# Kernel start-up: input and parameter loads split over two DMA queues, semaphore pre-charging moved later, and the first weight unit cut in halves

A Trainium2 kernel in raw Bass, reviewed for correctness before it was run.

## The reference

~~~python
import jax, jax.numpy as jnp
from jax import lax
import numpy as np
D_MODEL = 2048
BATCH = 1
SEQ = 256
DEPTH = 1
ATT_HEAD_DIM = 128
ATT_HEADS = D_MODEL // ATT_HEAD_DIM
ATT_KV_HEADS = ATT_HEADS // 4
ATT_GROUP = ATT_HEADS // ATT_KV_HEADS
WINDOW = 128
BLOCK = 128
ROPE_THETA = 10000.0
RWKV_HEAD_DIM = 64
RWKV_HEADS = D_MODEL // RWKV_HEAD_DIM
RWKV_DIM = RWKV_HEADS * RWKV_HEAD_DIM
DECAY_LORA = max(32, int(round(1.8 * D_MODEL ** 0.5 / 32)) * 32)
ICLR_LORA = max(32, int(round(1.8 * D_MODEL ** 0.5 / 32)) * 32)
GATE_LORA = max(32, int(round(0.6 * D_MODEL ** 0.8 / 32)) * 32)
D_FF = 4 * D_MODEL
NORM_EPS = 1e-6
GN_EPS = 64e-5
MASK_VALUE = -1e30
Q_COLS = ATT_HEADS * ATT_HEAD_DIM
KV_COLS = ATT_KV_HEADS * ATT_HEAD_DIM
SHIFT_SIZES = [RWKV_DIM, RWKV_DIM, RWKV_DIM, DECAY_LORA, DECAY_LORA, ICLR_LORA, ICLR_LORA, GATE_LORA]
SHIFT_COLS = sum(SHIFT_SIZES)
IN_SIZES = [Q_COLS, KV_COLS, KV_COLS, SHIFT_COLS, D_MODEL, D_MODEL]
IN_COLS = sum(IN_SIZES)
kernel_name = 'hybrid_swa_rwkv7_sandwich_block'
def _split(t, sizes):
    idx = [int(i) for i in np.cumsum(sizes)[:-1]]
    return jnp.split(t, idx, axis=-1)
def rms_norm(x, gain):
    x32 = x.astype(jnp.float32)
    y = x32 * lax.rsqrt(jnp.mean(x32 * x32, axis=-1, keepdims=True) + NORM_EPS)
    return (y * gain.astype(jnp.float32)).astype(x.dtype)
def rope_tables(T):
    pos = jnp.arange(T, dtype=jnp.float32)
    inv_freq = ROPE_THETA ** (-jnp.arange(0, ATT_HEAD_DIM, 2, dtype=jnp.float32) / ATT_HEAD_DIM)
    ang = pos[:, None] * inv_freq[None, :]
    return jnp.cos(ang), jnp.sin(ang)
def apply_rope(x, cos, sin):
    x1, x2 = jnp.split(x.astype(jnp.float32), 2, axis=-1)
    return jnp.concatenate([x1 * cos - x2 * sin, x2 * cos + x1 * sin], axis=-1).astype(x.dtype)
def banded_gqa_attention(q, k, v, sink):
    B, T = q.shape[0], q.shape[1]
    nb = T // BLOCK
    qb = q.reshape(B, nb, BLOCK, ATT_KV_HEADS, ATT_GROUP, ATT_HEAD_DIM)
    def windows(t):
        tp = jnp.pad(t, ((0, 0), (BLOCK, BLOCK), (0, 0), (0, 0)))
        tp = tp.reshape(B, nb + 2, BLOCK, ATT_KV_HEADS, ATT_HEAD_DIM)
        return jnp.concatenate([tp[:, :-2], tp[:, 1:-1], tp[:, 2:]], axis=2)
    kw, vw = windows(k), windows(v)
    scale = ATT_HEAD_DIM ** -0.5
    s = jnp.einsum('bnqkgd,bnskd->bnkgqs', qb, kw, preferred_element_type=jnp.float32) * scale
    qi = jnp.arange(BLOCK)[:, None]
    sj = jnp.arange(3 * BLOCK)[None, :]
    in_window = jnp.abs(sj - BLOCK - qi) <= WINDOW
    kpos = jnp.arange(nb)[:, None] * BLOCK - BLOCK + jnp.arange(3 * BLOCK)[None, :]
    in_range = (kpos >= 0) & (kpos < T)
    valid = in_window[None, :, :] & in_range[:, None, :]
    s = jnp.where(valid[None, :, None, None], s, MASK_VALUE)
    sink_col = jnp.broadcast_to(
        sink.astype(jnp.float32).reshape(ATT_KV_HEADS, ATT_GROUP)[None, None, :, :, None, None],
        s.shape[:-1] + (1,))
    p = jax.nn.softmax(jnp.concatenate([s, sink_col], axis=-1), axis=-1)[..., :-1]
    o = jnp.einsum('bnkgqs,bnskd->bnqkgd', p.astype(vw.dtype), vw, preferred_element_type=jnp.float32)
    return o.reshape(B, T, ATT_HEADS * ATT_HEAD_DIM)
def centred_token_shift(c, mu):
    prev = jnp.pad(c[:, :-1], ((0, 0), (1, 0), (0, 0)))
    nxt = jnp.pad(c[:, 1:], ((0, 0), (0, 1), (0, 0)))
    return c + mu * (0.5 * (prev + nxt) - c)
def wkv7_scan(r, decay, k, v, a_vec, b_vec, reverse):
    B = r.shape[0]
    xs = tuple(jnp.moveaxis(t, 1, 0) for t in (r, decay, k, v, a_vec, b_vec))
    S0 = jnp.zeros((B, RWKV_HEADS, RWKV_HEAD_DIM, RWKV_HEAD_DIM), jnp.float32)
    def step(S, inp):
        r_t, w_t, k_t, v_t, a_t, b_t = inp
        sa = jnp.einsum('bhij,bhj->bhi', S, a_t)
        S = S * w_t[:, :, None, :] + sa[..., None] * b_t[:, :, None, :] + v_t[..., None] * k_t[:, :, None, :]
        y = jnp.einsum('bhij,bhj->bhi', S, r_t)
        return S, y
    _, ys = lax.scan(step, S0, xs, reverse=reverse)
    return jnp.moveaxis(ys, 0, 1)
def rwkv7_direction(r, k, v, kk, wd, ad, w0, w_up, a0, a_up, k_a, reverse):
    B, T = r.shape[0], r.shape[1]
    heads = lambda t: t.reshape(B, T, RWKV_HEADS, RWKV_HEAD_DIM)
    w_log = -jax.nn.softplus(-(w0.astype(jnp.float32) + jnp.tanh(wd) @ w_up.astype(jnp.float32))) - 0.5
    decay = jnp.exp(-jnp.exp(w_log))
    a = jax.nn.sigmoid(a0.astype(jnp.float32) + ad @ a_up.astype(jnp.float32))
    k_mod = k * (1.0 + (a - 1.0) * k_a.astype(jnp.float32))
    y = wkv7_scan(heads(r), heads(decay), heads(k_mod), heads(v), -kk, kk * heads(a), reverse)
    return y, k_mod
def rwkv7_bidirectional(cols, mu, w0_fwd, w_up_fwd, w0_bwd, w_up_bwd, a0_fwd, a_up_fwd,
                        a0_bwd, a_up_bwd, g_up, k_k, k_a, r_k, ln_x_gain, ln_x_bias):
    c = centred_token_shift(cols.astype(jnp.float32), mu.astype(jnp.float32))
    r, k, v, wd_f, wd_b, ad_f, ad_b, gd = _split(c, SHIFT_SIZES)
    B, T = r.shape[0], r.shape[1]
    heads = lambda t: t.reshape(B, T, RWKV_HEADS, RWKV_HEAD_DIM)
    kk = heads(k * k_k.astype(jnp.float32))
    kk = kk / jnp.maximum(jnp.sqrt(jnp.sum(kk * kk, axis=-1, keepdims=True)), 1e-12)
    y_f, k_f = rwkv7_direction(r, k, v, kk, wd_f, ad_f, w0_fwd, w_up_fwd, a0_fwd, a_up_fwd, k_a, False)
    y_b, k_b = rwkv7_direction(r, k, v, kk, wd_b, ad_b, w0_bwd, w_up_bwd, a0_bwd, a_up_bwd, k_a, True)
    y = y_f + y_b
    mean = jnp.mean(y, axis=-1, keepdims=True)
    var = jnp.mean(jnp.square(y - mean), axis=-1, keepdims=True)
    y = ((y - mean) * lax.rsqrt(var + GN_EPS)).reshape(B, T, RWKV_DIM)
    y = y * ln_x_gain.astype(jnp.float32) + ln_x_bias.astype(jnp.float32)
    k_bonus = heads(0.5 * (k_f + k_b))
    r_k_h = r_k.astype(jnp.float32).reshape(RWKV_HEADS, RWKV_HEAD_DIM)
    bonus = jnp.sum(heads(r) * k_bonus * r_k_h, axis=-1, keepdims=True) * heads(v)
    g = jax.nn.sigmoid(gd) @ g_up.astype(jnp.float32)
    return (y + bonus.reshape(B, T, RWKV_DIM)) * g
def setup_inputs(seed: int = 0) -> dict:
    key = jax.random.key(seed)
    ks = jax.random.split(key, 26)
    f32 = jnp.float32
    nrm = lambda k, shape, scale: scale * jax.random.normal(k, shape, f32)
    gain = lambda k: 1.0 + 0.05 * jax.random.normal(k, (DEPTH, D_MODEL), f32)
    return {
        'x': jax.random.normal(ks[0], (BATCH, SEQ, D_MODEL), f32),
        'norm_pre_mix': gain(ks[1]),
        'w_in': nrm(ks[2], (DEPTH, D_MODEL, IN_COLS), D_MODEL ** -0.5),
        'mu_shift': jax.random.uniform(ks[3], (DEPTH, SHIFT_COLS), f32),
        'attn_sink': nrm(ks[4], (DEPTH, ATT_HEADS), 0.5),
        'w0_fwd': jax.random.uniform(ks[5], (DEPTH, RWKV_DIM), f32, -4.0, 0.5),
        'w_up_fwd': nrm(ks[6], (DEPTH, DECAY_LORA, RWKV_DIM), 0.1),
        'w0_bwd': jax.random.uniform(ks[7], (DEPTH, RWKV_DIM), f32, -4.0, 0.5),
        'w_up_bwd': nrm(ks[8], (DEPTH, DECAY_LORA, RWKV_DIM), 0.1),
        'a0_fwd': nrm(ks[9], (DEPTH, RWKV_DIM), 0.1),
        'a_up_fwd': nrm(ks[10], (DEPTH, ICLR_LORA, RWKV_DIM), 0.1),
        'a0_bwd': nrm(ks[11], (DEPTH, RWKV_DIM), 0.1),
        'a_up_bwd': nrm(ks[12], (DEPTH, ICLR_LORA, RWKV_DIM), 0.1),
        'g_up': nrm(ks[13], (DEPTH, GATE_LORA, RWKV_DIM), GATE_LORA ** -0.5),
        'k_k': 0.85 + nrm(ks[14], (DEPTH, RWKV_DIM), 0.05),
        'k_a': 1.0 + nrm(ks[15], (DEPTH, RWKV_DIM), 0.05),
        'r_k': nrm(ks[16], (DEPTH, RWKV_DIM), 0.1),
        'ln_x_gain': gain(ks[17]),
        'ln_x_bias': nrm(ks[18], (DEPTH, RWKV_DIM), 0.01),
        'w_out': nrm(ks[19], (DEPTH, D_MODEL, D_MODEL), D_MODEL ** -0.5),
        'norm_post_mix': gain(ks[20]),
        'norm_pre_ffn': gain(ks[21]),
        'w_ffn_up': nrm(ks[22], (DEPTH, D_MODEL, D_FF), D_MODEL ** -0.5),
        'w_ffn_down': nrm(ks[23], (DEPTH, D_FF, D_MODEL), D_FF ** -0.5),
        'norm_post_ffn': gain(ks[24]),
    }
def reference(x, norm_pre_mix, w_in, mu_shift, attn_sink, w0_fwd, w_up_fwd, w0_bwd, w_up_bwd,
              a0_fwd, a_up_fwd, a0_bwd, a_up_bwd, g_up, k_k, k_a, r_k, ln_x_gain, ln_x_bias,
              w_out, norm_post_mix, norm_pre_ffn, w_ffn_up, w_ffn_down, norm_post_ffn):
    B, T, _ = x.shape
    cos, sin = rope_tables(T)
    h = x
    for l in range(DEPTH):
        xn = rms_norm(h, norm_pre_mix[l])
        cols = xn @ w_in[l]
        q, k, v, rw_cols, gate_attn, gate_rwkv = _split(cols, IN_SIZES)
        q = apply_rope(q.reshape(B, T, ATT_KV_HEADS, ATT_GROUP, ATT_HEAD_DIM),
                       cos[None, :, None, None, :], sin[None, :, None, None, :])
        k = apply_rope(k.reshape(B, T, ATT_KV_HEADS, ATT_HEAD_DIM),
                       cos[None, :, None, :], sin[None, :, None, :])
        v = v.reshape(B, T, ATT_KV_HEADS, ATT_HEAD_DIM)
        o_attn = banded_gqa_attention(q, k, v, attn_sink[l])
        o_rwkv = rwkv7_bidirectional(rw_cols, mu_shift[l], w0_fwd[l], w_up_fwd[l], w0_bwd[l],
                                     w_up_bwd[l], a0_fwd[l], a_up_fwd[l], a0_bwd[l], a_up_bwd[l],
                                     g_up[l], k_k[l], k_a[l], r_k[l], ln_x_gain[l], ln_x_bias[l])
        merged = (jax.nn.sigmoid(gate_attn.astype(jnp.float32)) * o_attn
                  + jax.nn.sigmoid(gate_rwkv.astype(jnp.float32)) * o_rwkv)
        mix = merged.astype(x.dtype) @ w_out[l]
        h = h + rms_norm(mix, norm_post_mix[l])
        hn = rms_norm(h, norm_pre_ffn[l])
        ff = jnp.square(jax.nn.relu(hn @ w_ffn_up[l])) @ w_ffn_down[l]
        h = h + rms_norm(ff, norm_post_ffn[l])
    return h
_drawn_inputs = setup_inputs
def setup_inputs(seed=0):
    import zlib
    import numpy as np
    out = dict(_drawn_inputs(seed))
    spreads = {}
    factors = {'attn_sink': 8.0, 'a0_fwd': 2.713, 'a0_bwd': 2.847, 'k_k': 3.049, 'ln_x_bias': 8.0}
    for name, (base, spread) in spreads.items():
        noise = np.random.default_rng([zlib.crc32(name.encode()), seed]).standard_normal(out[name].shape)
        drawn = base * np.exp(spread * noise) if base else spread * noise
        out[name] = __import__('jax').numpy.asarray(drawn.astype(out[name].dtype))
    for name, factor in factors.items():
        out[name] = (out[name] * factor).astype(out[name].dtype)
    return out
~~~

## The kernel before

This version passed the check below.

Parts that the change does not touch are left out, as marked.

~~~python
from contextlib import ExitStack
import numpy as np
import concourse.bass as bass
from concourse import mybir
D = 2048
T = 256
P = 128
KT = D // P
HD = 128
KVH = 4
GRP = 4
PAIRS = D // P
DL = 96
GL = 256
FF = 4 * D
EPS = 1e-6
GN_EPS = 64e-5
DECAY_E = float(np.exp(-0.5))
P0SCALE = 2.0 ** 56
LV = 7
Q0, K0, V0 = 0, D, D + 512
SH0 = D + 1024
# ... lines 23 to 26 left out
C_ID, C_GM, C_CENT, C_HALF, C_SEL = 0, 128, 640, 768, 896
C_SM = C_SEL + 2
C_END = C_SM + P
CA_COS, CA_SIN, CA_MASK, CA_END = 0, 256, 512, 1024
PARAMS_A = ["mu_shift", "w0_fwd", "w0_bwd", "a0_fwd", "a0_bwd"]
PARAMS_B = ["k_k", "k_a", "r_k", "ln_x_gain", "ln_x_bias", "norm_pre_mix", "norm_pre_ffn"]
# ... lines 33 to 75 left out
def block_kernel(nc, I, cst_d, csa_d, lm_d, out_d):
    f32, f32r, i32 = mybir.dt.float32, mybir.dt.float32r, mybir.dt.int32
    ACT, ALU, AX = mybir.ActivationFunctionType, mybir.AluOpType, mybir.AxisListType
    w_in, w_out, w_up, w_dn = I["w_in"][0], I["w_out"][0], I["w_ffn_up"][0], I["w_ffn_down"][0]
    ctx = ExitStack()
    with ctx:
        nbuf = [0]
        def sb(name, shape, dt=f32, stack=ctx):
            return stack.enter_context(nc.sbuf_tensor(name, shape, dt))
        def sig(name, per=1):
            return Sig(ctx.enter_context(nc.semaphore(name)), per)
# ... lines 87 to 100 left out
        PB = [ctx.enter_context(nc.psum_tensor(f"bank{b}", [P, 512], f32)) for b in range(8)]
# ... lines 102 to 110 left out
        att = ExitStack()
        xtok = sb("xtok", [P, 2, D], stack=att)
        csa = sb("csa", [P, CA_END], stack=att)
        prow = sb("prow", [P, 3, P], stack=att)
        tokA = sb("tokA", [P, 2, T], stack=att)
        tokB = sb("tokB", [P, 2, T], stack=att)
# ... lines 117 to 122 left out
        prT = sb("prT", [P, 2, T], stack=att)
        sinkb = sb("sinkb", [P, 16], stack=att)
        sm = sb("sm", [P, 16], stack=att)
        att.close()
        rw = ExitStack()
        G = sb("G", [P, 4, 2, 4, P], stack=rw)
        CT = [sb(f"CT{c}", [P, 2, P], f32r, stack=rw) for c in range(2)]
        W = [sb(f"W{c}", [P, 2, P], f32r, stack=rw) for c in range(2)]
        TS = [sb(f"TS{c}", [P, 2, P], f32r, stack=rw) for c in range(2)]
        Dm = sb("Dm", [P, 2, 4, P], f32r, stack=rw)
        DT = sb("DT", [P, 2, 4, P], f32r, stack=rw)
# ... lines 134 to 149 left out
        AR = [sb(f"AR{d}", [P, 2, T], stack=rw) for d in range(2)]
# ... lines 151 to 163 left out
        KB = sb("KB", [P, 4, P], stack=rw)
        rhs = sb("rhs", [P, 4, 64], f32r, stack=rw)
        U = sb("U", [P, 2, 4, 64], stack=rw)
        Sm = sb("Sm", [P, 2, P], stack=rw)
        st = sb("st", [P, 8], stack=rw)
        ysb = sb("ysb", [P, T], stack=rw)
        yc = sb("yc", [P, T], stack=rw)
        ysq = sb("ysq", [P, T], stack=rw)
        bon = sb("bon", [P, T], stack=rw)
        AS = sb("AS", [P, 2, 2, P], stack=rw)
        pl = sb("pl", [P, 2], stack=rw)
        rw.close()
        mixers.close()
        ffn = ExitStack()
        acc = sb("acc", [P, 2, D], stack=ffn)
        hres = sb("hres", [P, 2, D], stack=ffn)
        gain = sb("gain", [P, D], stack=ffn)
        sb("ahead_of_ft", [P, 72], stack=ffn)
        ft = sb("ft", [P, 8, 2, T], f32r, stack=ffn)
        fa = sb("fa", [P, 2, T], stack=ffn)
        fs = sb("fs", [P, 2, T], stack=ffn)
        junk = sb("junk", [P, 8, 512], stack=ffn)
        fin = sb("fin", [P, 2, 512], stack=ffn)
        ffn.close()
        raw_full = [sig(f"raw_full{s}") for s in range(4)]
        w_hi, w_lo, w_used, d_evac = sig("w_hi"), sig("w_lo"), sig("w_used"), sig("d_evac")
        s = {}
        for name, per in dict(
            ld_x=1, ld_c=1, ld_c2=1, ld_p=1, n_sq=8, n_st=2, n_pow=1, x_n=2, x_tp=1, x_hi=1, x_lo=1, prm_ms=1,
            prm_tp=1, prm_ev=1, exp_ms=1,
            k_r1=1, k_r=1, v_tp=1, v_tok=1, q_r1=4, q_r=4, sc=4, sc_m=4, mx=4, mx2=4, neg=4,
            ex=4, esink=4, den=4, rden=4, prn=4, p_tp=4, p_T=4, pv=4, o_ev=4,
            ga_m=4, lo_nb=1, lo_df=1, lo_sh=1, lo_act=1, lo_fin=1, drv=1, zr=1, d_cp=4,
            up_ld=1, sh_nb=1, sh_df=1, shifted=1, gate_t=1, sqd=1, ss=1, ssm=1, rs=1, rrep=1, rbc=1, nkk=1, gg=2,
            kAB=1, rkd=1, lw=1, la=1, lg=1, tws=1, decs=2, tas=1, gups=1, scan=2, inv=2, ar=2, tt=2, bhs=2, km1=2, km2=2,
            khs=2, kbs=1, t2=1, vtp=1, vts=1, gram=4, gmask=8, dt0=2, d0p=2, d0=2, ctm=12, wmm=12, wev=12,
            ddm=10, dtm=12, tse=10, dup=10, dtup=12, kbtp=1, kbs2=1, rhsm=2, rhsc=2, um=2, ue=2, resm=2, rese=2, dum=2, due=2,
            smm=1, sme=1, ym=1, ye=1, ysqs=1, var=1, vars=1, vpow=1, vrep=1, vbc=1, bonm=1, bonv=1, asc=1, plc=1,
            y1=1, y2=1, y3=1, y4=1, y5=1,
            mg_hi=1, mg_lo=1, mg_last=1, x_free=1, part=1, p_ev=1, p_add=1, o_pl=1, o_cp=1, ld_h=1, ld_g=1, m_h=1,
            h_n=2, h_tp=1, h_hi=1, h_lo=1, up_re=8, up_ad=8, up_sq=8, up_hi=8, up_lo=8, dn_acc=4, f_g=1, f_last=1, f_o=1, ld_g2=1, done=1,
        ).items():
            s[name] = sig(name, per)
        CHARGED = [w_lo, d_evac] + [s[n] for n in (
            "k_r1", "q_r1", "k_r", "q_r", "v_tp", "sc", "sc_m", "esink", "p_tp", "p_T", "o_ev", "ga_m", "lg", "y5", "due", "dum", "gg", "vars",
            "ye", "rese", "y1", "ym", "y3", "sme", "asc", "kbtp", "gate_t", "shifted", "up_sq", "up_ad", "dn_acc", "o_cp")]
        for x in CHARGED:
            x.base = 1
        U_ATT, U_GA, U_RW0, U_LO, U_RW = 0, 24, 40, 44, 46
        U_OUT = U_RW + 4 * PAIRS
        U_FF = U_OUT + 16
        EARLY = 2
        STEPS = ((2, 2), (2, 2), (2, 3), (3, 2), (3, 2), (1, 2))
        FCH = 8
        IDLE = 40
# ... lines 219 to 225 left out
            return 16 * ((u_static - U_GA) // 4 + 1) + (16 * U_GA // 3 if u_static % 4 < 3 else 0)
        OUT = [(n, kc) for n in range(4) for kc in range(3)] + [(n, 3) for n in range(4)]
        def out_banks(n, kc):
            if n == 1 and kc == 3:
                return [PB[2], PB[7]]
            first = 0 if n < 2 else 2 * n - 1
            return PB[first:first + 2]
        def kept(b, n):
            return acc[:, b, 512 * n:512 * n + 512]
        block = ctx.enter_context(nc.Block())
        @block.sync
        def _(sp):
            def load(u_static, u_count, src, n=P, style="B"):
                slot = u_static % 4
                first_gates = isinstance(u_count, int) and u_count < U_GA + 4
                sp.wait_ge(w_lo.sem, w_lo.n(u_count - (2 if first_gates else 3)))
                if style == "B":
                    dst = raw[:, slot, :].rearrange("p (k c) -> p k c", k=KT)[:, :, 0:n]
                else:
                    dst = raw[:, slot, :].rearrange("p (k c) -> p k c", k=4)
                sp.dma_start(dst, src).then_inc(raw_full[slot].sem, 16)
            def cols(c, n=P):
                return w_in[:, bass.ds(c, n)].rearrange("(k p) c -> p k c", p=P)
            for b in range(2):
                sp.dma_start(xtok[:, b, :], I["x"][0][P * b:P * b + P, :]).then_inc(s["ld_x"].sem, 16)
            sp.dma_start(cst[:], cst_d).then_inc(s["ld_c"].sem, 16)
            for x in CHARGED:
                sp.sem_inc(x.sem, 1)
            for j in range(3):
                c = (K0, V0, Q0)[j]
                sp.dma_start(raw[:, j, :].rearrange("p (k c) -> p k c", k=KT), w_in[:, c:c + P].rearrange("(k p) c -> p k c", p=P))\
                    .then_inc(raw_full[j].sem, 16)
            sp.dma_start(csa[:], csa_d).then_inc(s["ld_c2"].sem, 16)
            sp.dma_start(lmk[:], lm_d).then_inc(s["ld_c2"].sem, 16)
            def attention_load(j, g, u, slot):
                c = (K0 + P * g, V0 + P * g)[j] if j < 2 else Q0 + P * (j - 2) + 4 * P * g
                sp.wait_ge(w_lo.sem, w_lo.n(u - 2))
                sp.dma_start(raw[:, slot, :].rearrange("p (k c) -> p k c", k=KT), cols(c)).then_inc(raw_full[slot].sem, 16)
            with sp.Fori(0, KVH - 1, 1) as i:
                for j in (3, 4, 5):
                    attention_load(j, i, 6 * i + j, j % 3)
                for j in (0, 1, 2):
                    attention_load(j, i + 1, 6 * i + 6 + j, j % 3)
            for j in (3, 4, 5):
                attention_load(j, KVH - 1, 6 * (KVH - 1) + j, j % 3)
            for j in range(4):
                load(U_GA + j, U_GA + j, cols(GA0 + P * j))
            with sp.Fori(0, 3, 1) as i:
                for j in range(4):
                    load(U_GA + j, 4 * i + 4 + U_GA + j, cols(GA0 + P * j + 4 * P + 4 * P * i))
            for j, c0 in enumerate((RK0, R0, RV0, GR0)):
                load(U_RW0 + j, U_RW0 + j, cols(c0))
            lora = [(LO0 + DL * j, DL) for j in range(4)] + [(LO0 + 4 * DL + P * j, P) for j in range(2)]
            for j, (c, n) in enumerate(lora):
                load(U_LO + j, U_LO + j, w_in[:, c:c + n].rearrange("(k p) c -> p k c", p=P), n)
            def pair_units(i):
                for j, c0 in enumerate((RK0, R0, RV0, GR0)):
                    load(U_RW + j, 4 * i + U_RW + j, cols(c0 + P * i))
            def pair_ups(i):
                if not isinstance(i, int) or i > 0:
                    sp.wait_ge(s["lg"].sem, s["lg"].before(i))
                for j, name in enumerate(("w_up_fwd", "w_up_bwd", "a_up_fwd", "a_up_bwd")):
                    sp.dma_start(upw[0:DL, j, :], I[name][0][:, bass.ds(P * i, P)]).then_inc(s["up_ld"].sem, 16)
                sp.dma_start(upg[:], I["g_up"][0][:, bass.ds(P * i, P)].rearrange("(k p) c -> p k c", p=P)).then_inc(s["up_ld"].sem, 16)
            sp.wait_ge(s["ga_m"].sem, s["ga_m"].n(16))
            sp.wait_ge(s["o_ev"].sem, s["o_ev"].n(16))
            pair_ups(0)
            pair_units(1)
            with sp.Fori(0, PAIRS - 2, 1) as i:
                pair_units(i + 2)
                pair_ups(i + 1)
            pair_ups(PAIRS - 1)
            for j, (n, kc) in enumerate(OUT):
                load(U_OUT + j, U_OUT + j, w_out[kc * 512:(kc + 1) * 512, 512 * n:512 * n + 512].rearrange("(k p) c -> p k c", p=P), style="A")
            with sp.Fori(0, FCH, 1) as i:
                for j in range(8):
                    load(U_FF + j, 16 * i + U_FF + j, w_up[:, bass.ds(P * j + 1024 * i, P)].rearrange("(k p) c -> p k c", p=P))
                for j in range(8):
                    nblk, kc = j // 2, j % 2
                    load(U_FF + 8 + j, 16 * i + U_FF + 8 + j,
                         w_dn[bass.ds(512 * kc + 1024 * i, 512), 512 * nblk:512 * nblk + 512].rearrange("(k p) c -> p k c", p=P), style="A")
            sp.wait_ge(s["m_h"].sem, s["m_h"].n(8))
            sp.dma_start(gain[:], I["norm_post_ffn"].partition_broadcast(P)[:, 0, :]).then_inc(s["ld_g2"].sem, 16)
            for b in range(2):
                for half in range(2):
                    sp.wait_ge(s["f_o"].sem, s["f_o"].n(2 * b + half + 1))
                    hs = slice(1024 * half, 1024 * half + 1024)
                    sp.dma_start(out_d[0][b * P:(b + 1) * P, hs], acc[:, b, hs]).then_inc(s["done"].sem, 16)
            sp.wait_ge(s["done"].sem, s["done"].n(64))
        @block.scalar
        def _(act):
            A = nc.scalar
            def cut_hi(u_static, u, half=None):
                if half == 1:
                    A.activation(whi[:, u_static % 2, 1024:], raw[:, u_static % 4, 1024:], ACT.Copy).then_inc(w_hi.sem, 1)
                    return
                slot = u_static % 4
                step = u - u_static
                act.wait_ge(raw_full[slot].sem, raw_full[slot].n(raw_count(u_static) + step * 4))
                if u_static >= 2:
                    act.wait_ge(w_used.sem, w_used.n(u - 1))
                if half is None:
                    A.activation(whi[:, u_static % 2, :], raw[:, slot, :], ACT.Copy).then_inc(w_hi.sem, 2)
                else:
                    A.activation(whi[:, u_static % 2, 0:1024], raw[:, slot, 0:1024], ACT.Copy).then_inc(w_hi.sem, 1)
            act.wait_ge(s["prm_ms"].sem, s["prm_ms"].n(1))
            mu = I["mu_shift"][0]
            for slot, names in ((0, PARAMS_A), (1, PARAMS_B)):
                row = 0
                for name in names:
                    v = mu[0:3 * D] if name == "mu_shift" else I[name][0]
                    n = v.shape[0] // P
                    act.dma_start(prow[row:row + n, slot, :], v.rearrange("(t c) -> t c", c=P)).then_inc(s["ld_p"].sem, 16)
                    row += n
            act.dma_start(prow[0:4, 2, 0:DL], mu[3 * D:3 * D + 4 * DL].rearrange("(t c) -> t c", c=DL)).then_inc(s["ld_p"].sem, 16)
            act.dma_start(prow[4:6, 2, :], mu[3 * D + 4 * DL:].rearrange("(t c) -> t c", c=P)).then_inc(s["ld_p"].sem, 16)
            act.dma_start(sinkb[:], I["attn_sink"].partition_broadcast(P)[:, 0, :]).then_inc(s["ld_p"].sem, 16)
            squares_out = mrg[:].rearrange("p k t -> p (k t)")
            act.wait_ge(s["ld_x"].sem, s["ld_x"].n(32))
            for b in range(2):
                for q in range(4):
                    c = 4 * b + q
                    A.activation(squares_out[:, 512 * c:512 * c + 512], xtok[:, b, 512 * q:512 * q + 512], ACT.Square,
                                 accum_out=small[:, c:c + 1]).then_inc(s["n_sq"].sem, 1)
            def hi_parts(turned, hi, banks, col, k0=0, k1=KT):
                for k in range(k0, k1):
                    act.wait_ge(s[turned].sem, k // 2 + 1)
                    A.activation(xT[:, k, 0, :], banks[(k // 2) % 4][:, T * (k % 2):T * (k % 2) + T], ACT.Copy,
                                 scale=pB[:, col + k:col + k + 1]).then_inc(s[hi].sem, 1)
            def cut_attention(u_static, i=0):
                slot = u_static % 3 if u_static < U_GA else u_static % 4
                act.wait_ge(raw_full[slot].sem, raw_full[slot].n(raw_count(u_static) + 32 * i))
                if u_static >= 2:
                    act.wait_ge(w_used.sem, w_used.n(u_static + 6 * i - 1))
                A.activation(whi[:, u_static % 2, :], raw[:, slot, :], ACT.Copy).then_inc(w_hi.sem, 2)
            def evacuate(j, g, u_static, u):
                act.wait_ge(w_used.sem, w_used.n(u + 1))
                bank = PB[u_static % 2]
                if j == 1:
                    act.wait_ge(s["v_tp"].sem, s["v_tp"].before(g))
                    A.activation(vf[:], bank[:, 0:T], ACT.Copy).then_inc(d_evac.sem, 1)
                    return
                if j == 0:
                    act.wait_ge(s["q_r1"].sem, s["q_r1"].before(g))
                else:
# ... lines 371 to 390 left out
                for qb in range(2):
                    x = A.activation(prb[:, h % 2, qb, :], scm[:, qb, :], ACT.Exp, bias=sm[:, 6 + qb:7 + qb],
                                     scale=float(HD) ** -0.5, accum_out=sm[:, 8 + qb:9 + qb])
                x.then_inc(s["ex"].sem, 1)
                A.activation(sm[:, 10:12], sm[:, 4:6], ACT.Exp).then_inc(s["esink"].sem, 1)
            def step(j, g, hg, u_static, i=0):
                u = u_static + 6 * i
                if g is None:
                    gate_tanh(j, 0)
                else:
                    evacuate(j, g, u_static, u)
                h = (j + 1) % 6
                if hg is not None and h < 4:
                    output(hg, h)
                h = (j + 2) % 6
                if hg is not None and h < 4:
                    turned(hg, h)
                if j == 2 and g is not None:
                    act.wait_ge(s["v_tp"].sem, s["v_tp"].at(g))
                    A.activation(vtok[:].rearrange("p a b -> p (a b)"), PB[2][:, 0:T], ACT.Copy).then_inc(s["v_tok"].sem, 1)
                cut_attention(u_static + 2, i)
                h = (j + 3) % 6
                if hg is not None and h < 4:
                    exponentials(hg, h)
            cut_attention(0)
            act.wait_ge(s["prm_ev"].sem, s["prm_ev"].n(3))
            hi_parts("x_tp", "x_hi", PB[2:6], 80, 0, 8)
            cut_attention(1)
            hi_parts("x_tp", "x_hi", PB[2:6], 80, 8, KT)
            for j in (0, 1, 2):
                step(j, 0, None, j)
            with act.Fori(0, KVH - 1, 1) as i:
                for j in (3, 4, 5):
                    step(j, i, i, j, i)
                for j in (0, 1, 2):
                    step(j, i + 1, i, 6 + j, i)
            for j in (3, 4, 5):
                step(j, KVH - 1, KVH - 1, 18 + j)
            for j in (0, 1, 2):
                step(j, None, KVH - 1, U_GA + j)
            gate_tanh(3, 0)
            cut_hi(U_GA + 5, U_GA + 5)
            with act.Fori(0, 3, 1) as i:
                for j in range(4):
                    gate_tanh(j, i + 1)
                    cut_hi(U_GA + j + 2, 4 * i + 4 + U_GA + j + 2)
            act.wait_ge(s["zr"].sem, s["zr"].n(7))
            act.wait_ge(s["drv"].sem, s["drv"].n(6))
            def dense(j, i):
# ... lines 440 to 445 left out
                else:
                    act.wait_ge(s["gate_t"].sem, s["gate_t"].before(i))
                slot = (1, 0, 2, 3)[j]
                A.activation(raw4[:, slot, 1:T + 1], PB[u_static % 2][:, 0:T], ACT.Copy).then_inc(s["d_cp"].sem, 1)
            def cut_pair(j, i, half=None):
                if i is not None:
                    u_static, u = pair_unit(j, i)
                    cut_hi(u_static + 2, u + 2, half)
            def decays(n):
                act.wait_ge(s["kbtp"].sem, s["kbtp"].before(n))
# ... lines 456 to 470 left out
            def low_rank(j):
# ... lines 472 to 479 left out
                A.activation(raw4[0:n, 0, 1:T + 1], PB[u % 2][0:n, 0:T], ACT.Copy).then_inc(d_evac.sem, 1)
                cut_hi(u + 2, u + 2)
                if j == 4:
                    rates(0)
# ... lines 484 to 618 left out
            pair(PAIRS - 1, None, PAIRS, PAIRS + 1)
            cut_hi(U_OUT + 8, U_OUT + 8)
            act.wait_ge(s["y5"].sem, s["y5"].n(16))
            merged_hi(15, 16)
            act.dma_start(gain[:], I["norm_post_mix"].partition_broadcast(P)[:, 0, :]).then_inc(s["ld_g"].sem, 16)
            act.dma_start(hres[:], I["x"][0].rearrange("(b p) c -> p b c", p=P)).then_inc(s["ld_h"].sem, 16)
            cut_hi(U_OUT + 9, U_OUT + 9)
            for b in range(2):
                keep_part(1, b)
            for u in range(U_OUT + 10, U_OUT + 14):
                cut_hi(u, u)
            def squares_of(n):
                for b in range(2):
# ... lines 632 to 637 left out
                    A.activation(junk[:, 2 * n + b, :], src, ACT.Square, accum_out=small[:, 16 + 4 * b + n:17 + 4 * b + n])\
                        .then_inc(s["n_sq"].sem, 1)
            for n in range(3):
                cut_hi(U_OUT + 14 + n, U_OUT + 14 + n)
                squares_of(n)
            squares_of(3)
            cut_hi(U_FF + 1, U_FF + 1)
            def sumsq(src, norm, b, q):
                col = 16 * norm + 4 * b + q
                A.activation(junk[:, 4 * b + q, :], src[:, b, 512 * q:512 * q + 512], ACT.Square, accum_out=small[:, col:col + 1])\
                    .then_inc(s["n_sq"].sem, 1)
            act.wait_ge(s["n_sq"].sem, s["n_sq"].before(2))
            for b in range(2):
                for q in range(4):
# ... lines 652 to 655 left out
            def cut_first(u_static, u):
                slot = u_static % 4
                act.wait_ge(raw_full[slot].sem, raw_full[slot].n(raw_count(u_static) + (u - u_static) * 4))
                act.wait_ge(w_used.sem, w_used.n(u - 1))
                A.activation(whi[:, u_static % 2, 0:1024], raw[:, slot, 0:1024], ACT.Copy).then_inc(w_hi.sem, 1)
            def chunk(i, last):
                for j in range(16):
# ... lines 663 to 672 left out
                    if not (last and j >= 14):
                        cut_hi(u + 2, 16 * i + u + 2, 1)
                    if last and j in (11, 13, 15):
                        n = (j - 11) // 2
# ... lines 677 to 686 left out
        def _(dve):
            V = nc.vector
            def cut_lo(u_static, u, half=None):
                dve.wait_ge(w_hi.sem, w_hi.n(2 * u + (1 if half == 0 else 2)))
                part = {None: slice(0, 2048), 0: slice(0, 1024), 1: slice(1024, 2048), 2: slice(1024, 1536), 3: slice(1536, 2048)}[half]
                x = V.tensor_tensor(wlo[:, u_static % 2, part], raw[:, u_static % 4, part], whi[:, u_static % 2, part].bitcast(f32),
                                    ALU.subtract)
                if half not in (0, 2):
                    x.then_inc(w_lo.sem, 1)
            def rstd(col, norm, eps=EPS):
                dve.wait_ge(s["n_sq"].sem, s["n_sq"].at(norm))
                V.tensor_reduce(small[:, col + 8:col + 10], small[:, col:col + 8].rearrange("p (b q) -> p b q", b=2), AX.X, ALU.add)\
                    .then_inc(s["n_st"].sem, 1)
                dve.wait_ge(s["n_st"].sem, s["n_st"].at(norm, 1))
                V.tensor_scalar(small[:, col + 10:col + 12], small[:, col + 8:col + 10], 1.0 / D, eps, ALU.mult, ALU.add)\
                    .then_inc(s["n_st"].sem, 1)
            V.memset(prow[:], 0.0).then_inc(s["prm_ms"].sem, 1)
            V.memset(epsh[:], -0.5).then_inc(s["exp_ms"].sem, 1)
            rstd(0, 0)
            dve.wait_ge(s["prm_tp"].sem, s["prm_tp"].n(3))
            V.tensor_copy(pA[:], PB[7][:, 0:112]).then_inc(s["prm_ev"].sem, 1)
            V.tensor_copy(pB[:], PB[7][:, 128:240]).then_inc(s["prm_ev"].sem, 1)
            V.tensor_copy(muL[:], PB[7][:, 256:262]).then_inc(s["prm_ev"].sem, 1)
            dve.wait_ge(s["prm_ev"].sem, s["prm_ev"].n(3))
            def diagonals(norm, col, name):
                dve.wait_ge(s["n_pow"].sem, s["n_pow"].at(norm))
                for b in range(2):
                    V.tensor_scalar(diag[:, b, :], ident, small[:, col + 12 + b:col + 13 + b], None, ALU.mult).then_inc(s[name].sem, 1)
            def lo_parts(hi, lo, banks, col, k0=0, k1=KT):
                for k in range(k0, k1):
                    if k % 2 == 0:
                        dve.wait_ge(s[hi].sem, k + 2)
                    V.scalar_tensor_tensor(xT[:, k, 1, :], banks[(k // 2) % 4][:, T * (k % 2):T * (k % 2) + T], pB[:, col + k:col + k + 1],
                                           xT[:, k, 0, :].bitcast(f32), ALU.mult, ALU.subtract).then_inc(s[lo].sem, 1)
            diagonals(0, 0, "x_n")
            cut_lo(0, 0)
            lo_parts("x_hi", "x_lo", PB[2:6], 80, 0, 8)
            cut_lo(1, 1)
            lo_parts("x_hi", "x_lo", PB[2:6], 80, 8, KT)
            dve.wait_ge(s["ld_c2"].sem, s["ld_c2"].n(32))
            cos, sin = csa[:, CA_COS:CA_COS + T], csa[:, CA_SIN:CA_SIN + T]
            wmask = csa[:, CA_MASK:CA_MASK + 2 * T]
            def rotate(j, g):
                r1, r2 = (s["k_r1"], s["k_r"]) if j == 0 else (s["q_r1"], s["q_r"])
                m = 1 if j == 0 else j - 1
                dst = kr[:] if j == 0 else qr[:, j % 2, :]
                if j == 0:
                    dve.wait_ge(s["q_r"].sem, s["q_r"].before(g))
                else:
                    dve.wait_ge(s["k_r"].sem, s["k_r"].at(g))
                    dve.wait_ge(s["q_r"].sem, s["q_r"].at(g, j - 2))
                V.tensor_tensor(tokB[:, 0, :], tokA[:, 0, :], cos, ALU.mult)
                V.tensor_tensor(tokB[:, 1, :], tokA[:, 1, :], sin, ALU.mult).then_inc(r1.sem, 1)
                dve.wait_ge(r1.sem, r1.at(g, m))
                if j == 0:
                    dve.wait_ge(s["sc"].sem, s["sc"].before(g))
                elif j >= 4:
                    dve.wait_ge(s["sc"].sem, s["sc"].at(g, j - 3))
                V.tensor_tensor(dst, tokB[:, 0, :], tokB[:, 1, :], ALU.add).then_inc(r2.sem, 1)
            def gate_product(j, i):
# ... lines 747 to 750 left out
            def maxima(g, h):
# ... lines 752 to 756 left out
                dve.wait_ge(s["mx"].sem, s["mx"].at(g, h + 1))
                sink = sinkb[:, bass.ds(4 * g + h, 1)]
                V.tensor_scalar(sm[:, 2:4], sm[:, 0:2], float(HD) ** -0.5, sink, ALU.mult, ALU.max).then_inc(s["mx2"].sem, 1)
                dve.wait_ge(s["mx2"].sem, s["mx2"].at(g, h + 1))
                V.tensor_scalar(sm[:, 6:8], sm[:, 2:4], -1.0, None, ALU.mult)
                V.tensor_scalar(sm[:, 4:6], sm[:, 2:4], -1.0, sink, ALU.mult, ALU.add).then_inc(s["neg"].sem, 1)
            def normalise(g, h):
# ... lines 764 to 771 left out
                x.then_inc(s["prn"].sem, 1)
            def cut_attention(u_static, i=0):
                slot = u_static % 3 if u_static < U_GA else u_static % 4
                dve.wait_ge(w_hi.sem, w_hi.n(2 * (u_static + 6 * i) + 2))
                V.tensor_tensor(wlo[:, u_static % 2, :], raw[:, slot, :], whi[:, u_static % 2, :].bitcast(f32), ALU.subtract)\
                    .then_inc(w_lo.sem, 1)
            def step(j, g, hg, u_static, i=0):
# ... lines 779 to 784 left out
                elif j != 1:
                    dve.wait_ge(d_evac.sem, d_evac.n(u + 1))
                    rotate(j, g)
                cut_attention(u_static + 2, i)
                if hg is not None and h < 4:
                    normalise(hg, h)
# ... lines 791 to 801 left out
            gate_product(3, 0)
            cut_lo(U_GA + 5, U_GA + 5)
            with dve.Fori(0, 3, 1) as i:
                for j in range(4):
                    gate_product(j, i + 1)
                    cut_lo(U_GA + j + 2, 4 * i + 4 + U_GA + j + 2)
            dve.wait_ge(s["ga_m"].sem, s["ga_m"].n(16))
            dve.wait_ge(s["zr"].sem, s["zr"].n(7))
            dve.wait_ge(s["drv"].sem, s["drv"].n(6))
            def low_rank(j):
# ... lines 812 to 819 left out
                V.scalar_tensor_tensor(dst, yc[0:n, :], muL[0:n, j:j + 1], raw4[0:n, 0, 1:T + 1], ALU.mult, ALU.add).then_inc(s["lo_sh"].sem, 1)
                cut_lo(u + 2, u + 2)
            def cut_pair(j, i, half=None):
                if i is not None:
                    u_static, u = pair_unit(j, i)
                    cut_lo(u_static + 2, u + 2, half)
            def dense(j, i):
                if isinstance(i, int) and i >= PAIRS:
                    return
                u_static, u = pair_unit(j, i)
                dve.wait_ge(s["d_cp"].sem, s["d_cp"].at(i, j + 1))
                row = raw4[:, (1, 0, 2, 3)[j], 1:T + 1]
                V.tensor_tensor(row, row, PB[u_static % 2][:, T:2 * T], ALU.add).then_inc(d_evac.sem, 1)
            blocks = lambda t: t.rearrange("p (a b) -> p a b", a=2)
            r, k, v = sh[:, 0, :], sh[:, 1, :], sh[:, 2, :]
# ... lines 835 to 956 left out
            def pair(i, n, d1, d2):
                w = lambda name, k=None: dve.wait_ge(s[name].sem, s[name].at(i, k))
                nx = Prep(n) if n is not None else None
                for l in range(1, LV):
                    for d in range(2):
                        nn = 2 * (l - 1) + d + 1
                        w("dtm", nn)
                        if l < LV - 1:
                            w("tse", nn)
                        half = woven(DT, l, 2 * d, 2)
                        inc(V.tensor_tensor(half, half.bitcast(f32), in_blocks(PB[6 if d == 0 else 7][:, 0:T], l), ALU.add), "dtup")
                        if l < LV - 1:
                            w("ddm", nn)
                            half = woven(Dm, l, 2 * d, 2)
                            inc(V.tensor_tensor(half, half.bitcast(f32), in_blocks(PB[5 if d == 0 else 2][:, 0:T], l), ALU.add), "dup")
                        if l == 1:
                            cut_pair(1, d1, 2 + d)
# ... lines 974 to 1014 left out
                if nx is None:
# ... lines 1016 to 1019 left out
                    tail.scale()
                    cut_lo(U_OUT + 8, U_OUT + 8, 0)
                    tail.add_bonus()
                    tail.gate()
# ... lines 1024 to 1088 left out
            pair(PAIRS - 1, None, PAIRS, PAIRS + 1)
            cut_lo(U_OUT + 8, U_OUT + 8, 1)
            dve.wait_ge(s["y5"].sem, s["y5"].n(16))
            dve.wait_ge(s["mg_hi"].sem, s["mg_hi"].n(5))
            V.tensor_tensor(xT[:, 15, 1, :], mrg[:, 15, :], xT[:, 15, 0, :].bitcast(f32), ALU.subtract).then_inc(s["mg_last"].sem, 1)
            for u in range(U_OUT + 9, U_OUT + 14):
                cut_lo(u, u)
            def add_part(n):
                dve.wait_ge(w_used.sem, w_used.n(U_OUT + 13 + n))
# ... lines 1098 to 1100 left out
            def scaled(n):
                for b in range(2):
                    dve.wait_ge(s["n_sq"].sem, s["n_sq"].n(8 + 2 * n + b + 1))
                    x = V.tensor_tensor(kept(b, n), out_banks(n, 3)[b][:, :], gain[:, 512 * n:512 * n + 512], ALU.mult)
                x.then_inc(s["o_cp"].sem, 1)
# ... lines 1106 to 1112 left out
            rstd(16, 1, 4 * EPS)
            dve.wait_ge(s["n_pow"].sem, s["n_pow"].at(1))
            dve.wait_ge(s["ld_h"].sem, s["ld_h"].n(16))
            dve.wait_ge(s["o_cp"].sem, s["o_cp"].n(2))
# ... lines 1117 to 1168 left out
            rstd(48, 3)
            dve.wait_ge(s["n_pow"].sem, s["n_pow"].at(3))
            dve.wait_ge(s["f_g"].sem, s["f_g"].n(7))
            def finished(dst, src, b, c0, c1):
# ... lines 1173 to 1178 left out
        def _(pool):
            Gp = nc.gpsimd
            def power(norm, col):
                pool.wait_ge(s["n_st"].sem, s["n_st"].at(norm))
                Gp.tensor_tensor(small[:, col + 12:col + 14], small[:, col + 10:col + 12], epsh[:, 0:2], ALU.pow).then_inc(s["n_pow"].sem, 1)
            pool.wait_ge(s["exp_ms"].sem, s["exp_ms"].n(1))
            power(0, 0)
            pool.wait_ge(s["ld_c2"].sem, s["ld_c2"].n(32))
            Gp.memset(raw4[:], 0.0).then_inc(s["zr"].sem, 1)
            Gp.memset(lact[:], 0.0).then_inc(s["zr"].sem, 1)
# ... lines 1189 to 1195 left out
            Gp.tensor_scalar(der[:, 96:112], pB[:, 0:16], -1.0, None, ALU.mult).then_inc(s["drv"].sem, 1)
            pool.wait_ge(s["x_tp"].sem, s["x_tp"].n(8))
            for d in range(2):
                Gp.memset(G[:, :, d, :, :], 0.0).then_inc(s["zr"].sem, 1)
            pool.wait_ge(s["ld_c"].sem, s["ld_c"].n(16))
            pool.wait_ge(s["zr"].sem, s["zr"].n(7))
            for d in range(2):
# ... lines 1203 to 1269 left out
            for n in range(2):
                for b in range(2):
                    pool.wait_ge(s["n_sq"].sem, s["n_sq"].n(8 + 2 * n + b + 1))
                    Gp.tensor_tensor(kept(b, n), kept(b, n), gain[:, 512 * n:512 * n + 512], ALU.mult).then_inc(s["o_pl"].sem, 1)
            power(1, 16)
            power(2, 32)
            pool.wait_ge(s["ld_g2"].sem, s["ld_g2"].n(16))
            for n in range(3):
                for b in range(2):
                    pool.wait_ge(s["n_sq"].sem, s["n_sq"].n(24 + 2 * n + b + 1))
                    Gp.tensor_tensor(kept(b, n), kept(b, n), gain[:, 512 * n:512 * n + 512], ALU.mult).then_inc(s["f_g"].sem, 1)
            power(3, 48)
        @block.tensor
        def _(pe):
            M = nc.tensor.matmul
# ... lines 1285 to 1306 left out
            def unit_a(u_static, u, act_tiles, banks, first, last, done=None):
# ... lines 1308 to 1319 left out
                return x
            pe.wait_ge(s["ld_c"].sem, s["ld_c"].n(16))
            pe.wait_ge(s["ld_p"].sem, s["ld_p"].n(16 * (len(PARAMS_A) + len(PARAMS_B) + 3)))
            for q in range(3):
                nc.tensor.transpose(PB[7][:, P * q:P * q + P], prow[:, q, :], ident).then_inc(s["prm_tp"].sem, 1)
            def token_tiles(src, banks, ready, free, done, u_static, u, unit):
                products = lambda k2: (pe.wait_ge(s[free].sem, 2 * k2 + 2), unit(u_static, u, 2 * k2, 2 * k2 + 2))
# ... lines 1327 to 1740 left out
INS = ["x", "norm_pre_mix", "w_in", "mu_shift", "attn_sink", "w0_fwd", "w_up_fwd", "w0_bwd", "w_up_bwd", "a0_fwd", "a_up_fwd",
       "a0_bwd", "a_up_bwd", "g_up", "k_k", "k_a", "r_k", "ln_x_gain", "ln_x_bias", "w_out", "norm_post_mix", "norm_pre_ffn",
       "w_ffn_up", "w_ffn_down", "norm_post_ffn"]
def kernel(**inputs):
# ... lines 1745 to 1751 left out
    for name, arr in [(n, _np.ascontiguousarray(inputs[n])) for n in INS] + [("constants", c), ("attn_constants", a), ("level_masks", lm)]:
        arrays[f"in_{name}"] = arr
        aps[name] = nc.dram_tensor(f"in_{name}", arr.shape, _mybir.dt.from_np(arr.dtype), kind="ExternalInput").ap()
    out = nc.dram_tensor("out", (1, T, D), _mybir.dt.float32, kind="ExternalOutput").ap()
# ... lines 1756 to 1759 left out
~~~

## The change

The change shortens the time before the first matmul. The two token blocks of `x` get a semaphore each, so the squares of block 0 start while block 1 is still arriving. The `PARAMS_B` rows and the sink row move from the ACT queue to the SP queue. The initial `sem_inc` of the `CHARGED` semaphores goes behind the first three weight loads, so that those loads are issued earlier. The first weight unit is cut into its hi and lo parts in two halves, so ACT and DVE overlap on it.

~~~diff
--- before.py
+++ after.py
@@ -188,9 +188,9 @@
         raw_full = [sig(f"raw_full{s}") for s in range(4)]
         w_hi, w_lo, w_used, d_evac = sig("w_hi"), sig("w_lo"), sig("w_used"), sig("d_evac")
         s = {}
         for name, per in dict(
-            ld_x=1, ld_c=1, ld_c2=1, ld_p=1, n_sq=8, n_st=2, n_pow=1, x_n=2, x_tp=1, x_hi=1, x_lo=1, prm_ms=1,
+            ld_x0=1, ld_x1=1, ld_c=1, ld_c2=1, ld_p=1, n_sq=8, n_st=2, n_pow=1, x_n=2, x_tp=1, x_hi=1, x_lo=1, prm_ms=1,
             prm_tp=1, prm_ev=1, exp_ms=1,
             k_r1=1, k_r=1, v_tp=1, v_tok=1, q_r1=4, q_r=4, sc=4, sc_m=4, mx=4, mx2=4, neg=4,
             ex=4, esink=4, den=4, rden=4, prn=4, p_tp=4, p_T=4, pv=4, o_ev=4,
             ga_m=4, lo_nb=1, lo_df=1, lo_sh=1, lo_act=1, lo_fin=1, drv=1, zr=1, d_cp=4,
@@ -246,16 +246,23 @@
                 sp.dma_start(dst, src).then_inc(raw_full[slot].sem, 16)
             def cols(c, n=P):
                 return w_in[:, bass.ds(c, n)].rearrange("(k p) c -> p k c", p=P)
             for b in range(2):
-                sp.dma_start(xtok[:, b, :], I["x"][0][P * b:P * b + P, :]).then_inc(s["ld_x"].sem, 16)
+                sp.dma_start(xtok[:, b, :], I["x"][0][P * b:P * b + P, :]).then_inc(s[f"ld_x{b}"].sem, 16)
             sp.dma_start(cst[:], cst_d).then_inc(s["ld_c"].sem, 16)
-            for x in CHARGED:
-                sp.sem_inc(x.sem, 1)
+            sp.wait_ge(s["prm_ms"].sem, s["prm_ms"].n(1))
+            row = 0
+            for name in PARAMS_B:
+                n = I[name][0].shape[0] // P
+                sp.dma_start(prow[row:row + n, 1, :], I[name][0].rearrange("(t c) -> t c", c=P)).then_inc(s["ld_p"].sem, 16)
+                row += n
             for j in range(3):
                 c = (K0, V0, Q0)[j]
                 sp.dma_start(raw[:, j, :].rearrange("p (k c) -> p k c", k=KT), w_in[:, c:c + P].rearrange("(k p) c -> p k c", p=P))\
                     .then_inc(raw_full[j].sem, 16)
+            sp.dma_start(sinkb[:], I["attn_sink"].partition_broadcast(P)[:, 0, :]).then_inc(s["ld_p"].sem, 16)
+            for x in CHARGED:
+                sp.sem_inc(x.sem, 1)
             sp.dma_start(csa[:], csa_d).then_inc(s["ld_c2"].sem, 16)
             sp.dma_start(lmk[:], lm_d).then_inc(s["ld_c2"].sem, 16)
             def attention_load(j, g, u, slot):
                 c = (K0 + P * g, V0 + P * g)[j] if j < 2 else Q0 + P * (j - 2) + 4 * P * g
@@ -329,21 +336,19 @@
                 else:
                     A.activation(whi[:, u_static % 2, 0:1024], raw[:, slot, 0:1024], ACT.Copy).then_inc(w_hi.sem, 1)
             act.wait_ge(s["prm_ms"].sem, s["prm_ms"].n(1))
             mu = I["mu_shift"][0]
-            for slot, names in ((0, PARAMS_A), (1, PARAMS_B)):
-                row = 0
-                for name in names:
-                    v = mu[0:3 * D] if name == "mu_shift" else I[name][0]
-                    n = v.shape[0] // P
-                    act.dma_start(prow[row:row + n, slot, :], v.rearrange("(t c) -> t c", c=P)).then_inc(s["ld_p"].sem, 16)
-                    row += n
+            row = 0
+            for name in PARAMS_A:
+                v = mu[0:3 * D] if name == "mu_shift" else I[name][0]
+                n = v.shape[0] // P
+                act.dma_start(prow[row:row + n, 0, :], v.rearrange("(t c) -> t c", c=P)).then_inc(s["ld_p"].sem, 16)
+                row += n
             act.dma_start(prow[0:4, 2, 0:DL], mu[3 * D:3 * D + 4 * DL].rearrange("(t c) -> t c", c=DL)).then_inc(s["ld_p"].sem, 16)
             act.dma_start(prow[4:6, 2, :], mu[3 * D + 4 * DL:].rearrange("(t c) -> t c", c=P)).then_inc(s["ld_p"].sem, 16)
-            act.dma_start(sinkb[:], I["attn_sink"].partition_broadcast(P)[:, 0, :]).then_inc(s["ld_p"].sem, 16)
             squares_out = mrg[:].rearrange("p k t -> p (k t)")
-            act.wait_ge(s["ld_x"].sem, s["ld_x"].n(32))
             for b in range(2):
+                act.wait_ge(s[f"ld_x{b}"].sem, s[f"ld_x{b}"].n(16))
                 for q in range(4):
                     c = 4 * b + q
                     A.activation(squares_out[:, 512 * c:512 * c + 512], xtok[:, b, 512 * q:512 * q + 512], ACT.Square,
                                  accum_out=small[:, c:c + 1]).then_inc(s["n_sq"].sem, 1)
@@ -411,9 +416,10 @@
                 cut_attention(u_static + 2, i)
                 h = (j + 3) % 6
                 if hg is not None and h < 4:
                     exponentials(hg, h)
-            cut_attention(0)
+            for half in range(2):
+                cut_hi(0, 0, half)
             act.wait_ge(s["prm_ev"].sem, s["prm_ev"].n(3))
             hi_parts("x_tp", "x_hi", PB[2:6], 80, 0, 8)
             cut_attention(1)
             hi_parts("x_tp", "x_hi", PB[2:6], 80, 8, KT)
@@ -718,9 +724,10 @@
                         dve.wait_ge(s[hi].sem, k + 2)
                     V.scalar_tensor_tensor(xT[:, k, 1, :], banks[(k // 2) % 4][:, T * (k % 2):T * (k % 2) + T], pB[:, col + k:col + k + 1],
                                            xT[:, k, 0, :].bitcast(f32), ALU.mult, ALU.subtract).then_inc(s[lo].sem, 1)
             diagonals(0, 0, "x_n")
-            cut_lo(0, 0)
+            for half in range(2):
+                cut_lo(0, 0, half)
             lo_parts("x_hi", "x_lo", PB[2:6], 80, 0, 8)
             cut_lo(1, 1)
             lo_parts("x_hi", "x_lo", PB[2:6], 80, 8, KT)
             dve.wait_ge(s["ld_c2"].sem, s["ld_c2"].n(32))
~~~

## The check

The check is the build for the chip, then a run in the instruction-level simulator with its race detector on. The run must end, and the outputs must be finite and agree with the reference within bounds. The ways it can end:

A. it passes
B. a data race: two accesses to the same memory (SBUF, PSUM or DRAM) that nothing orders, a PSUM bank conflict among them
C. a semaphore race: a wait that different increments can meet, or an increment or clear that is not ordered with a wait and can change what the wait sees
D. deadlock or hang: instructions wait on each other for ever, whether the build finds the cycle, the simulator stops, or the run times out
E. NaN or inf turns up in an output or on the way
F. wrong values: finite, but they differ from the reference by more than the check allows
G. a read of memory that was never written or still holds another tile's data, or an access out of bounds
H. the build refuses the kernel: no space, an operand or instruction that the hardware rules do not allow, or a check of the builder such as low-precision accumulation
I. the chip stops the program with an error

## The review, before the run

**Pre-charging, the riskiest move.** Every semaphore in `CHARGED` has `base = 1`, and SP supplies that 1 with `sp.sem_inc(x.sem, 1)`. Before the change this ran ahead of the three `raw` loads. Any engine that had seen `raw_full` was therefore ordered after the charge. Now the charge follows the `raw` loads and the `sinkb` load.

- Most charged semaphores stay ordered. DVE waits for `ld_c2` before `rotate`, and Pool waits for it before its memsets. `csa` and `lmk` are still issued after the charge.
- ACT waits for `q_r1.before(0)`, value 1, before its first K evacuation. The charge alone can meet that wait, because DVE's first `q_r1` increment comes after `ld_c2`. `d_evac` is charged before `q_r1` in list order, so it is covered. ACT waits for the `v_tp` charge itself before it evacuates V.
- `w_lo` is different. DVE increments it at `cut_lo(0, 0, 1)` and at `cut_lo(1, 1)`, both before `dve.wait_ge(s["ld_c2"].sem, ...)`.
- What DVE knows of SP by then comes through `w_hi` (from `raw_full[0]` and `raw_full[1]`), `n_sq` (from `ld_x0`, `ld_x1`) and `prm_tp` (from `ld_p`, `ld_c`). SP issues all of those DMAs before the charge. Pool's `power(0, 0)` also precedes its `ld_c2` wait. No shown edge puts the charge before either increment.

With numbers: PE's wait for unit 0 should be `w_lo.n(1)` = 2, meant as charge plus first cut. The second cut needs only `x_hi` 8, hence `x_tp` 4. Four banks `PB[2:6]` allow four transposes before any product, if `token_tiles` lags by four; its body is hidden. Then cut 0 plus cut 1 also make 2 without the charge, and nothing orders cut 1 after PE's wait. Two sets of increments can meet one wait.

The data would still be right, since cut 0 belongs to either set, and the charge should come early in simulated time. A detector that works on ordering can still report it. SP's own wait `w_lo.n(1)` for load 3 follows the charge in program order and is sound.

**`ld_p`.** SP now adds 7 + 1 DMAs and ACT adds 5 + 2. That is 15 × 16 = 240, exactly `16 * (5 + 7 + 3)`. The visible wait is for the full total, so mixing two queues is harmless. The page "DMA: Bandwidth & Descriptors" of the Trainium skill says only the full count means the data landed, and the full count is what PE waits for.

**`prow`.** DVE's memset signals `prm_ms`, and both issuing engines wait for it. SP writes slot 1, rows 0 to 111; ACT writes slots 0 and 2. The writes are disjoint and initialised.

**`sinkb`.** DVE reads it in `maxima`, after `prm_tp`, which follows the full `ld_p`. Safe.

**`xtok`.** ACT waits for 16 on each `ld_x{b}` before that block's squares. DVE waits for all eight `n_sq`, and PE should reach `xtok` through `x_n`. No visible line still names `ld_x`.

**Halved first unit.** ACT raises `w_hi` by 1 per half, and DVE waits for 1 and then 2. The total of 2 per unit is kept. `w_lo` rises once, after half 1, and half 0 precedes it on the same engine; the tail uses the same pattern. Slot 0 is the same under `% 4` and `% 3`, and `raw_count(0)` is unchanged.

**Deadlock.** SP's new wait is on DVE's first instruction, which waits for nothing. No cycle.

**Resources and numerics.** One more semaphore, about 156 in all. There is no new SBUF or PSUM, and the arithmetic is unchanged.

**Least trusted place:** the `for x in CHARGED` loop behind the `raw` loads, as it affects `w_lo`.

A 42%, B 3%, C 47%, D 2%, E 1%, F 1%, G 1%, H 2%, I 1%

Forecast: C.

## The result

The version failed with a semaphore race.

~~~text
SemaphoreRace: DVE (I-1920) increments semaphore 105:w_lo from 2 to 3 and is not ordered after PE (I-4101)'s wait for it >= 2, which can be met by SP (I-67) (incremented it to 1) and also by this update: on hardware the wait may pass after either.
~~~

## The repair

A later version passed the same check. Against the failing version:

~~~diff
--- before.py
+++ after.py
@@ -249,25 +249,24 @@
             for b in range(2):
                 sp.dma_start(xtok[:, b, :], I["x"][0][P * b:P * b + P, :]).then_inc(s[f"ld_x{b}"].sem, 16)
             sp.dma_start(cst[:], cst_d).then_inc(s["ld_c"].sem, 16)
             sp.wait_ge(s["prm_ms"].sem, s["prm_ms"].n(1))
             row = 0
             for name in PARAMS_B:
                 n = I[name][0].shape[0] // P
                 sp.dma_start(prow[row:row + n, 1, :], I[name][0].rearrange("(t c) -> t c", c=P)).then_inc(s["ld_p"].sem, 16)
                 row += n
+            for x in CHARGED:
+                sp.sem_inc(x.sem, 1)
             for j in range(3):
                 c = (K0, V0, Q0)[j]
                 sp.dma_start(raw[:, j, :].rearrange("p (k c) -> p k c", k=KT), w_in[:, c:c + P].rearrange("(k p) c -> p k c", p=P))\
                     .then_inc(raw_full[j].sem, 16)
-            sp.dma_start(sinkb[:], I["attn_sink"].partition_broadcast(P)[:, 0, :]).then_inc(s["ld_p"].sem, 16)
-            for x in CHARGED:
-                sp.sem_inc(x.sem, 1)
             sp.dma_start(csa[:], csa_d).then_inc(s["ld_c2"].sem, 16)
             sp.dma_start(lmk[:], lm_d).then_inc(s["ld_c2"].sem, 16)
             def attention_load(j, g, u, slot):
                 c = (K0 + P * g, V0 + P * g)[j] if j < 2 else Q0 + P * (j - 2) + 4 * P * g
                 sp.wait_ge(w_lo.sem, w_lo.n(u - 2))
                 sp.dma_start(raw[:, slot, :].rearrange("p (k c) -> p k c", k=KT), cols(c)).then_inc(raw_full[slot].sem, 16)
             with sp.Fori(0, KVH - 1, 1) as i:
                 for j in (3, 4, 5):
                     attention_load(j, i, 6 * i + j, j % 3)
@@ -339,18 +338,19 @@
             mu = I["mu_shift"][0]
             row = 0
             for name in PARAMS_A:
                 v = mu[0:3 * D] if name == "mu_shift" else I[name][0]
                 n = v.shape[0] // P
                 act.dma_start(prow[row:row + n, 0, :], v.rearrange("(t c) -> t c", c=P)).then_inc(s["ld_p"].sem, 16)
                 row += n
             act.dma_start(prow[0:4, 2, 0:DL], mu[3 * D:3 * D + 4 * DL].rearrange("(t c) -> t c", c=DL)).then_inc(s["ld_p"].sem, 16)
             act.dma_start(prow[4:6, 2, :], mu[3 * D + 4 * DL:].rearrange("(t c) -> t c", c=P)).then_inc(s["ld_p"].sem, 16)
+            act.dma_start(sinkb[:], I["attn_sink"].partition_broadcast(P)[:, 0, :]).then_inc(s["ld_p"].sem, 16)
             squares_out = mrg[:].rearrange("p k t -> p (k t)")
             for b in range(2):
                 act.wait_ge(s[f"ld_x{b}"].sem, s[f"ld_x{b}"].n(16))
                 for q in range(4):
                     c = 4 * b + q
                     A.activation(squares_out[:, 512 * c:512 * c + 512], xtok[:, b, 512 * q:512 * q + 512], ACT.Square,
                                  accum_out=small[:, c:c + 1]).then_inc(s["n_sq"].sem, 1)
             def hi_parts(turned, hi, banks, col, k0=0, k1=KT):
                 for k in range(k0, k1):
~~~

## Which parts matter

Each of these was run through the same check:

- only the part of the repair at lines 258 to 258 (from `for j in range(3):`) of the failing version: failed with a data race ("RaceCondition: Single-core race (core 0) / WRITE(raw) without proper synchronization with prior op WRITE(raw) that updates raw_full0 to 16, but this WRITE only waited on raw_full0 >= 0. Both are SDMA packets (numbered per (queue, engine) ring, over the whole run, in the order their producers registered them): prior is packets on HWDGE queue of SP (qSPDynamicHW) engines 0,1,2,3,4,5,6,7,8,9,10,11,12,13,14,15 (#10 on engine 0); current is packets on HWDGE queue of SP (qSPDynamicHW) engines 0,1,2,3,4,5,6,7,8,9,10,11,12,13,14,15 (#16 on engine 0): same ring (")
- only the part of the repair at lines 262 to 264 (from `sp.dma_start(sinkb[:], I["attn_sink"].partition_broadcast(P)[:, 0, :])`) of the failing version: deadlocked ("DeadlockException: Deadlock detected! / simulate(): machine quiescent with 51 timeline(s) still parked — deadlock: /   core 0 I-1861: parked on SemWait { wait: SyncWait { sync_type: semaphore, id: 121, ant_name: Some("prm_tp"), wait_mode: sem_ge_imm, wait_value: Some(3), wait_reg: None }, receive_overhead_ns: 7 }")
- only the part of the repair at lines 348 to 348 (from `squares_out = mrg[:].rearrange("p k t -> p (k t)")`) of the failing version: failed with a data race ("RaceCondition: Single-core race (core 0) / WRITE(sinkb) without proper synchronization with prior op WRITE(sinkb) that updates ld_p to 224, but this WRITE only waited on ld_p >= 0. Both are SDMA packets (numbered per (queue, engine) ring, over the whole run, in the order their producers registered them): prior is packets on HWDGE queue of Activation (qActDynamicHW) engines 0,1,2,3,4,5,6,7,8,9,10,11,12,13,14,15 (#7 on engine 0); current is packets on HWDGE queue of SP (qSPDynamicHW) engines 0,1,2,3,4,5,6,7,8,9,10,11,12,13,14,15 (#13 on engine 0): differen")
- the repair without its part at lines 258 to 258 (from `for j in range(3):`) of the failing version: deadlocked ("DeadlockException: Deadlock detected! / simulate(): machine quiescent with 44 timeline(s) still parked — deadlock: /   core 0 I-1901: parked on SemWait { wait: SyncWait { sync_type: semaphore, id: 107, ant_name: Some("d_evac"), wait_mode: sem_ge_imm, wait_value: Some(2), wait_reg: None }, receive_overhead_ns: 11 }")
- the repair without its part at lines 262 to 264 (from `sp.dma_start(sinkb[:], I["attn_sink"].partition_broadcast(P)[:, 0, :])`) of the failing version: failed with a data race ("RaceCondition: Single-core race (core 0) / WRITE(sinkb) without proper synchronization with prior op WRITE(sinkb) that updates ld_p to 224, but this WRITE only waited on ld_p >= 0. Both are SDMA packets (numbered per (queue, engine) ring, over the whole run, in the order their producers registered them): prior is packets on HWDGE queue of Activation (qActDynamicHW) engines 0,1,2,3,4,5,6,7,8,9,10,11,12,13,14,15 (#7 on engine 0); current is packets on HWDGE queue of SP (qSPDynamicHW) engines 0,1,2,3,4,5,6,7,8,9,10,11,12,13,14,15 (#13 on engine 0): differen")
- the repair without its part at lines 348 to 348 (from `squares_out = mrg[:].rearrange("p k t -> p (k t)")`) of the failing version: deadlocked ("DeadlockException: Deadlock detected! / simulate(): machine quiescent with 51 timeline(s) still parked — deadlock: /   core 0 I-1895: parked on SemWait { wait: SyncWait { sync_type: semaphore, id: 121, ant_name: Some("prm_tp"), wait_mode: sem_ge_imm, wait_value: Some(3), wait_reg: None }, receive_overhead_ns: 7 }")

## Why

**The fault.** The loop `for x in CHARGED:` / `sp.sem_inc(x.sem, 1)` stands behind the three `raw` loads and the `sinkb` load. Every semaphore in `CHARGED` has `base = 1`, and this loop supplies that 1. `w_lo` is first in the list.

DVE's first two `w_lo` increments come from `cut_lo(0, 0, half)` at half 1 and from `cut_lo(1, 1)`. Both stand before `dve.wait_ge(s["ld_c2"].sem, s["ld_c2"].n(32))`. What DVE has waited for until then goes back to `ld_x0`, `ld_x1`, `ld_c`, `ld_p`, `raw_full[0]` and `raw_full[1]`. SP issues its share of all of these ahead of the charge. So no shown wait orders the charge before either cut.

In the simulated run the charge still came first: SP took `w_lo` to 1, the first cut to 2, the second to 3. "From 2 to 3" is therefore the second DVE increment, `cut_lo(1, 1)`. PE waits for `>= 2`. Two sets reach 2: the charge with the first cut, or both cuts without the charge.

The second cut would do no harm if it came after PE's wait, but nothing forces that. It needs `w_hi` 4 and, through `lo_parts(..., 0, 8)`, `x_hi` 8, hence `x_tp` 4. The tool states that it is not ordered after PE's wait. PE's own lines are not shown, so reading its 2 as `w_lo.n(1)` is an inference.

Before the change the charge preceded the `raw` loads. The chain `raw_full[0]`, ACT's cut, `w_hi`, DVE's cut put it ahead of both cuts, so only the charge and the first cut could bring the count to 2.

**The repair.** The part at line 258 puts the charge loop ahead of the `raw` loads, and the part at 262 to 264 deletes it from its late place. Together they restore that chain. This cures the missing order and does not merely silence the check.

The rest moves the `sinkb` load back to ACT: the deletion in 262 to 264 and the insertion at 348. With the charge ahead of the `raw` loads this has, by the code, no bearing on `w_lo`. The split of `ld_x`, the `PARAMS_B` loads on SP and the halved first unit stay in the version that passed, so they do not cause it by themselves.

**What the part runs show.** They mostly show that insertions and deletions belong together.

- 258 alone charges twice. The count is one too high, which fits SP overwriting `raw` slot 0 early: a race on `raw`.
- 262 to 264 alone, or the repair without 348, leaves `sinkb` unloaded. `ld_p` ends at 14 × 16 = 224 against 240. In code order PE waits for `ld_p`, then transposes and raises `prm_tp`; DVE waits for `prm_tp` 3 and never gets it.
- 348 alone, or the repair without 262 to 264, loads `sinkb` twice: a race on `sinkb`.
- The repair without 258 has no charge at all. For K (`j == 0`) ACT's `evacuate` waits for `q_r1.before(g)`, presumably ahead of its `d_evac` increment, which is not shown; the wait on `d_evac` for 2 stays parked, which fits.

No run moves the charge alone and leaves `sinkb` on SP. By the code that should restore the order for `w_lo` (not run). Whether another charged semaphore had the same fault is not settled, since only the first report is shown.

## On a chip

For the reported wait probably only the checker objects: either set that reaches 2 contains the first cut, so the `wlo` slot that PE is taken to need is written, and a late charge only keeps the count one lower. This rests on the code shown and on reading PE's hidden wait as the one for unit 0; no skill page settles it, no run on a chip is shown, and the other charged semaphores were not examined for this.

## The review in hindsight

The review forecast the right letter and named the right loop and semaphore. The deciding step was to list what DVE knows of SP before its first two `w_lo` increments and to find that "SP issues all of those DMAs before the charge". It then did the sum, "cut 0 plus cut 1 also make 2 without the charge", and worked out that `cut_lo(1, 1)` comes after `x_hi` 8, hence `x_tp` 4. The tool's message has the same elements: PE's wait for 2, SP's increment to 1, DVE's increment from 2 to 3.

The review also kept apart whether the data would be right and whether the detector would report. Its 42% for a pass fits PE's lines being left out; that doubt was fair. No real flaw in the argument shows in the result.

## What to carry to other kernels

When an initial increment gives a semaphore its base value, check whether every other increment of that semaphore is ordered after it, not merely later in simulated time. When such an increment is moved past DMAs, follow which completion waits carried its order to the other engines, and count whether a wait can now be met without it. Moving a charge or a counted load takes both the insertion and the deletion: the part runs show that doing half leaves a count short and hangs, or does the work twice and races.
